# A change to a kernel

A Trainium2 kernel in raw Bass. Each change is traced through the code before it is run; then its result is given, and at the end why.

## The inputs

From the reference program:

~~~python
D_MODEL = 1024
BATCH = 1
SEQ = 512
DEPTH = 2
HEAD_DIM = 64
N_Q_HEADS = 8
N_KV_HEADS = 2
ATTN_WIDTH = N_Q_HEADS * HEAD_DIM
KV_WIDTH = N_KV_HEADS * HEAD_DIM
LRU_HEADS = 4
LRU_WIDTH = LRU_HEADS * HEAD_DIM
CONV_GROUPS = 4
CONV_WIDTH = CONV_GROUPS * HEAD_DIM
MIX_WIDTH = ATTN_WIDTH + LRU_WIDTH + CONV_WIDTH
IN_SPLITS = (ATTN_WIDTH, KV_WIDTH, KV_WIDTH, LRU_WIDTH, LRU_WIDTH, CONV_WIDTH, CONV_WIDTH, CONV_WIDTH)
IN_PROJ_WIDTH = sum(IN_SPLITS)
WINDOW = 128
BLOCK = 128
LRU_CONV_K = 4
SHORT_CONV_K = 3
LRU_C = 8.0
D_FF = ((8 * D_MODEL // 3 + 127) // 128) * 128
N_SUBLAYERS = 3
N_MOD = 3 * N_SUBLAYERS
EPS = 1e-6
NEG_INF = -1e30
GRID_W = 64
CTX_LEN = 256
N_MIXERS = 4
QBLOCK = 128
ROPE_BASE = 10000.0
LN_EPS = 1e-5
RMS_EPS = 1e-6
NEG_INF_2 = -1e30
DEEPNORM_ALPHA = (2.0 * DEPTH) ** 0.25
DEEPNORM_BETA = (8.0 * DEPTH) ** -0.25
MLA_HEADS = 16
MLA_NOPE_DIM = 64
MLA_ROPE_DIM = 32
MLA_V_DIM = 64
MLA_Q_LORA = 384
MLA_KV_LORA = 256
NA_HEADS = 16
NA_ROWS = 8
def setup_inputs(seed=0):
    out = dict(first_inputs(seed))
    for name, value in second_inputs(seed + 1).items():
        if name != "x":
            out[name + "_2"] = value
    return out
def setup_inputs(seed=0):
    import zlib
    import numpy as np
    out = dict(_drawn_inputs(seed))
    spreads = {}
    factors = {'attn_sinks': 2.971,
     'lru_gate_a_b': 8.0,
     'lru_gate_x_b': 8.0,
     'g_final': 2.831,
     'ctx_2': 5.454,
     'ada_b_2': 8.0,
     'ffn_conv_b_2': 37.583,
     'mla_q_norm_2': 8.0,
     'mla_kv_norm_2': 8.0,
     'mla_w_qb_2': 4.497,
     'na_rpb_2': 64.0}
    for name, (base, spread) in spreads.items():
        noise = np.random.default_rng([zlib.crc32(name.encode()), seed]).standard_normal(out[name].shape)
        drawn = base * np.exp(spread * noise) if base else spread * noise
        out[name] = jnp.asarray(drawn.astype(out[name].dtype))
    for name, factor in factors.items():
        out[name] = (out[name] * factor).astype(out[name].dtype)
    return out
~~~

## The kernel

This version passes the check below. Parts that the changes do not touch are left out, as marked.

~~~python
import numpy as np
import concourse.bass as bass
from concourse import mybir
F32 = mybir.dt.float32
F32R = mybir.dt.float32r
ACT = mybir.ActivationFunctionType
ALU = mybir.AluOpType
AX_X = mybir.AxisListType.X
ds = bass.ds
P = 128
D = 1024
S = 512
C = 256
KD = D // P
DEPTH = 2
FF = 2816
FC = FF // P
# ... lines 18 to 25 left out
NQ, HD = 8, 64
# ... lines 27 to 36 left out
PER = 4
# ... lines 38 to 40 left out
ROWS = S // GRID
# ... lines 42 to 45 left out
        self.at = {}
# ... lines 47 to 53 left out
        self.eng, self.sem, self.n = eng, sem, 0
# ... lines 55 to 62 left out
    def loop(self, count, per, body, unroll=0):
# ... lines 64 to 78 left out
    return [
        ("c", rows(a["c"], "a (k q) -> (a k) q")),
        ("c_2", rows(a["c_2"], "a (k q) -> (a k) q")),
        ("c_ctx", rows(a["c_ctx_2"], "(k q) -> k q")),
        ("b_mod", rows(a["b_mod"], "l (k q) -> (l k) q")),
        ("ada_b", rows(a["ada_b_2"], "l (k q) -> (l k) q")),
        ("g_norm", rows(a["g_norm"], "l s (k q) -> (l s k) q")),
        ("g_final", rows(a["g_final"], "(k q) -> k q")),
        ("ln1_g", rows(a["ln1_g_2"], "l (k q) -> (l k) q")),
        ("ln1_b", rows(a["ln1_b_2"], "l (k q) -> (l k) q")),
        ("ln2_g", rows(a["ln2_g_2"], "l (k q) -> (l k) q")),
        ("ln2_b", rows(a["ln2_b_2"], "l (k q) -> (l k) q")),
        ("fconv_w", rows(a["ffn_conv_w_2"], "l t (k q) -> (l t k) q")),
        ("fconv_b", rows(a["ffn_conv_b_2"], "l (k q) -> (l k) q")),
        ("lconv_w", rows(a["lru_conv_w"], "l t (k q) -> (l t k) q")),
        ("lconv_b", rows(a["lru_conv_b"], "l (k q) -> (l k) q")),
        ("gate_a_b", rows(a["lru_gate_a_b"], "l (k q) -> (l k) q")),
        ("gate_x_b", rows(a["lru_gate_x_b"], "l (k q) -> (l k) q")),
        ("lam", rows(a["lru_lambda"], "l (k q) -> (l k) q")),
        ("sconv_w", rows(a["sc_conv_w"], "l t (k q) -> (l t k) q")),
        ("q_norm", rows(a["mla_q_norm_2"], "l (k q) -> (l k) q")),
        ("kv_norm", rows(a["mla_kv_norm_2"], "l (k q) -> (l k) q")),
    ]
def weight_panels(w):
    return w.rearrange("(k p) n -> p k n", p=P)
def gu_step(w, half, norm_first, gemv=None, lanes=1, conv=None, N=S, ctx=False):
    k0, n = HALVES[half]
    wp = weight_panels(w)
    return dict(kind="gu", iters=n // 2, shapes=[(KD, 2 * P)] * 2, n=n, wait_h=norm_first, gemv=gemv, lanes=lanes, conv=conv, k0=k0, N=N, ctx=ctx,
                dma=lambda i, j: [(None, wp[:, :, ds((j if conv is None else 1 - j) * FF + k0 * P + (i * 2 if j else i) * (P if j else 2 * P), 2 * P)])],
                totals=dict(g_read=n // 2, product=n // 2, hid_hi=n // 2, hid_lo=n // 2,
                            g_affine=n // 2 if conv is not None else 0, g_conv=n // 2 if conv is not None else 0,
                            u_affine=n // 2 if conv is not None else 0,
                            **(dict(u_first=1, u_first_affine=1, first_product=1, first_hi=1, first_lo=1) if conv is not None else {})))
SUMS = {None: {}, "ln": {}, "square": dict(squared=KD, square_summed=1), "mean": dict(mean_summed=1)}
HT = S // 2
def tail_of(step):
    return [KD - 1] if step["kind"] == "dn" else [KD - 2, KD - 1]
def squares_before_tail(n):
    return dict(squared=KD - n, pre_summed=1)
def ctx_in_of(i, j):
    return ((0,), (1, 2), (3,), (4, 5), (6,), (7,), (), ())[2 * i + j]
def dn_step(w, half, gate, gemv=None, lanes=1, N=S, ctx=False, sums=None, turns_rows=False, ctx_in=None):
    k0, nk = HALVES[half]
    wp = weight_panels(w)
    return dict(kind="dn", iters=KD // 2, shapes=[(nk, P)] * 2, nk=nk, gate=gate, gemv=gemv, lanes=lanes, N=N, ctx=ctx, sums=sums, turns_rows=turns_rows, ctx_in=ctx_in,
                dma=lambda i, j: [(None, wp[:, k0:k0 + nk, ds(j * P + i * (2 * P), P)])],
                totals=dict(down0=KD // 2, down1=KD // 2, **(squares_before_tail(1) if sums == "square" else SUMS[sums]),
                            **(dict(hc_tr=KD // 2, hc_in=KD // 2) if turns_rows else {}), **(dict(h_full=KD, h_hi=KD, h_ready=KD) if ctx_in else {})))
def proj_step(dma, gate, ctx_gate=None, sums=None, order=tuple(range(KD))):
    return dict(kind="proj", iters=2, shapes=[(KD, 2 * P)] * 2, gate=gate, ctx_gate=ctx_gate, sums=sums, order=order, N=S, ctx=False,
                dma=dma, totals=dict(proj0=2, proj1=2, **(squares_before_tail(2) if sums == "square" else SUMS[sums])))
def mods_of(l):
    m, cm = (lambda k: 2 * G_ADA + l * 2 * ADA_PANELS + k * KD), (lambda k: CTX_COL + l * 2 * ADA_PANELS + k * KD)
    return mods_step(G_ADA + (l + 1) * ADA_PANELS, [(m(0), m(6), m(0)), (cm(0), cm(6), m(0))], None,
                     plus=[(m(1), None), (m(4), None), (cm(1), None), (cm(4), None)])
def plan_block2(a, col, last_dn):
    steps = []
    for l in range(DEPTH):
        m = lambda k: 2 * G_ADA + l * 2 * ADA_PANELS + k * KD
        cm = lambda k: CTX_COL + l * 2 * ADA_PANELS + k * KD
        wo = weight_panels((a["mla_w_o_2"] if l == 0 else a["na_w_o_2"])[0])
        w_gu, w_dn = a["ffn_w_in_2"][l], a["ffn_w_out_2"][l]
        conv = (col["fconv_w"] + l * 3 * 2 * FC, col["fconv_b"] + l * 2 * FC)
        ln = lambda n, p: col[f"ln{n}_{p}"] + l * KD
        if l == 0:
            steps += [rms_step((m(1), m(0)), last_dn, None, g=col["g_final"]),
                      mla_in_step(a), mla_step(a),
                      dict(kind="gather", ctx=True, totals=dict(h_hi=KD + 1, h_ready=1 + KD // 2, oc_low=KD // 2)),
                      dict(kind="alpha", ctx=True, totals={})]
        else:
            steps += [dict(na_step(a), before=steps[-1])]
        steps += [dict(proj_step(lambda i, j, wo=wo: [(None, wo[:, :, ds(j * 2 * P + i * (4 * P), 2 * P)])], m(2),
# ... lines 152 to 154 left out
        ln_c = [] if l else [dict(norm_step("ln_x", ln(1, "g"), ln(1, "b"), N=C, ctx=True, then=(cm(4), cm(3)), dst="c1"), inside=True)]
        steps += [gu_step(w_gu, 0, True, conv=conv), *ln_c, dict(dn_step(w_dn, 0, m(5)), inner=ln_c[0] if ln_c else None, update=ln_x1),
                  gu_step(w_gu, 1, False, conv=conv), dn_step(w_dn, 1, m(5), sums="ln" if l else "mean")]
        if l == 1:
            steps += [end_step(steps[-1], a["ln2_g_2"][l:l + 1, :], a["ln2_b_2"][l:l + 1, :])]
        else:
            m1, cm1 = (lambda k: m(k) + 2 * ADA_PANELS), (lambda k: cm(k) + 2 * ADA_PANELS)
            ln_x = dict(norm_step("ln_x", ln(2, "g"), ln(2, "b"), fused=True, then=(m1(1), m1(0))), inside=True)
            ln_x["totals"].update(r_made=1, x_scaled=KD)
            steps += [dict(gu_step(w_gu, 0, True, conv=conv, N=C, ctx=True), inner=ln_x), ln_x, dict(dn_step(w_dn, 0, cm(5), N=C, ctx=True), inner=ln_x),
                      gu_step(w_gu, 1, False, conv=conv, N=C, ctx=True),
                      dn_step(w_dn, 1, cm(5), N=C, ctx=True, sums="mean"),
                      dict(norm_step("ln_x", ln(2, "g"), ln(2, "b"), N=C, ctx=True, then=(cm1(1), cm1(0)), fused=True, dst="ch"), late=True)]
    return steps
def mla_in_step(a):
# ... lines 170 to 175 left out
    return dict(kind="mla_in", iters=1, shapes=[(KD, hi - lo) for lo, hi in spans] + [(KD, P)],
                dma=dma,
                totals=dict(low_out=4, low_sq=5, low_sum=2, low_dev=2, low_made=2, low_spread=2, low_full=5, low_hi=5, low_lo=5,
                            pe_rot=1, pe_key=1, rope_in=48))
def mla_step(a):
# ... lines 181 to 183 left out
    def dma(i, j):
        w, per, first, second = ((wq, DQ, NOPE, ROPE), (wkv, P, NOPE, HD))[j]
# ... lines 186 to 190 left out
    return dict(kind="mla", iters=n, shapes=[(3, PER * DQ), (2, PER * P)], dma=dma,
                totals=dict(fill_made=11 * n, fill_out=11 * n, q_rot=n,
# ... lines 193 to 200 left out
def na_step(a):
# ... lines 202 to 208 left out
    return dict(kind="na", iters=1, shapes=[(KD, 2 * P)] * len(NA_PANELS), dma=dma,
                totals=dict(fill_made=na_made(32), fill_out=33, bias_in0=PER // 2 * n * 16 * ROWS, bias_in1=PER // 2 * n * 16 * ROWS,
# ... lines 211 to 243 left out
def norm_step(mode, A, B=None, N=S, ctx=False, dst="h", then=None, fused=False):
# ... lines 245 to 253 left out
    if mode in ("rms_x", "ln_x"):
        tot.update(x_new=KD)
    if mode in ("rms_h", "mod_h") or then:
        tot.update(h_full=KD, h_hi=KD, h_ready=KD)
    return dict(kind="norm", mode=mode, A=A, B=B, N=N, ctx=ctx, dst=dst, then=then, fused=fused, totals=tot)
def rms_step(then, tail, mods, g=None):
    n = 0 if tail is None else len(tail_of(tail))
    tot = dict(deviation=2, r_made=2, r_spread=2, h_full=2 * KD, h_hi=2 * KD, h_ready=2 * KD)
# ... lines 262 to 265 left out
    return dict(kind="rms", then=then, tail=tail, mods=mods, g=g, totals=tot)
def ln_step(tail, A, B, then):
    tot = dict(half_used=1, half_added=1, mean_summed=2, centred=2 * KD, squared=2 * KD, square_summed=2, deviation=2, r_made=2, r_spread=2,
# ... lines 269 to 271 left out
    return dict(kind="ln", tail=tail, A=A, B=B, then=then, totals=tot)
def end_step(tail, g, b):
    return dict(kind="end", tail=tail, affine=(g, b),
                totals=dict(half_used=1, half_added=1, row_tr=8, row_copied=8, mean_made=2, row_squared=4, deviation=2, o_out=4, affine_in=32))
def mods_step(need, lo, hi, plus=(), half=()):
    return dict(kind="mods", need=need, spans=[(lo, hi, lo)] if isinstance(lo, int) else lo, plus=plus, half=half, totals={})
def plan_block1(a, col):
    steps = [dict(kind="prologue", gemvs=range(PROLOGUE), totals=dict(c_turned=1, row_tile=7, row_col=7, x_tr=KD, x_in=KD, c_act=1, rows_squared=4, vector_done=len(BY_VECTOR) - 1))]
# ... lines 280 to 285 left out
        before = steps[-1] if l else None
# ... lines 287 to 310 left out
def mixer_step(a, l):
# ... lines 312 to 323 left out
    return dict(kind="mixer", iters=1, shapes=[(KD, 2 * P)] * 8, dma=dma, l=l, w=a["w_in"][l],
                totals=dict(in_evac=13, mix_fill=5, lconv=2, gates_mm=2, gates_r=2, gates_i=2, lru_t=1, lru_m=1, lru_q=1, lru_a=1, lru_s=1, v_turned=1, v_in=1,
# ... lines 326 to 336 left out
def build(nc, a, out):
    rows = vector_rows(a)
    col, at = {}, 0
# ... lines 340 to 345 left out
    PLAN = plan_block1(a, col)
    PLAN = PLAN + plan_block2(a, col, PLAN[-1])
    ctx_panels = []
    n_panels, n_gemvs, group_first, raw_count, raw_user = 0, 0, [], [0] * 4, [None] * 4
    for st in PLAN:
# ... lines 351 to 384 left out
    streams = [st for st in PLAN if st["shapes"]]
    for before, st in zip(streams, streams[1:]):
        st["cols_before"] = before["kind"] == "gu" and before["conv"] is not None
    for st, following in zip(streams, streams[1:] + [None]):
        st["following"] = following
    for before, st in zip(PLAN, PLAN[1:]):
        st["pre"] = before if before["kind"] in ("rms", "ln") else None
    totals = Counts()
    for st in PLAN:
# ... lines 394 to 409 left out
    h_hi = sb("h_hi", [P, KD * S], F32R)
    h_lo = sb("h_lo", [P, KD * S], F32R)
    raw = sb("raw", [P, 2, 2048])
    w_hi = sb("w_hi", [P, 2, 2048], F32R)
    w_lo = sb("w_lo", [P, 2, 2048], F32R)
# ... lines 415 to 418 left out
    hid_hi = sb("hid_hi", [P, 12 * S], F32R)
    hid_lo = sb("hid_lo", [P, 12 * S], F32R)
# ... lines 421 to 523 left out
    ps_all = nc.alloc_psum_tensor("ps_all", [P, 8, S], F32)
    ps_g, ps_u, ps_d = ps_all[:, 0:2, :], ps_all[:, 2:4, :], ps_all[:, 4:6, :]
# ... lines 526 to 543 left out
    sem = {n: nc.alloc_semaphore(n) for n in names}
# ... lines 545 to 554 left out
    def proj_rows(st, k, s=slice(0, S)):
# ... lines 556 to 566 left out
    def tail_bank(t, k, h):
        bank = (5, 4)[h] if t["kind"] == "dn" else (2, 4)[h] + k - (KD - 2)
# ... lines 569 to 571 left out
    def w_view(t, slot, shape):
        nk, n = shape
        return t[:, slot, 0:nk * n].rearrange("p (k n) -> p k n", n=n)
    def ahead(st, i, j, last):
        per = len(st["shapes"])
# ... lines 577 to 604 left out
        per = 16 * sum(st["n_dma"][j % 2::2])
# ... lines 606 to 610 left out
    def _(sp):
        def load_panel(st, i, j):
# ... lines 613 to 615 left out
                sp.wait_ge(sem["panel_used"], ctx_first)
            elif in_parts(st):
                sp.wait_ge(sem["w_split_lo"], st["raw_at"][i, j][2] + 1)
            elif isinstance(i, int) and i == 0 and j < 2:
                if st["p0"]:
                    sp.wait_ge(sem["w_split_lo"], st["raw_before"][j] + 1)
            else:
                sp.wait_ge(sem["w_split_lo"], number(st, i, j) - 1)
# ... lines 624 to 656 left out
        for st in PLAN:
# ... lines 658 to 668 left out
            elif st["kind"] == "mixer":
# ... lines 670 to 675 left out
                for m, name in enumerate(("lru_gate_a_w", "lru_gate_x_w")):
                    for h in range(4):
# ... lines 678 to 681 left out
                        sp.dma_start(gate_w[q:q + HD, m, h // 2, q:q + HD], a[name][l, h]).then_inc(sem["misc_in"], 16)
# ... lines 683 to 691 left out
            elif st["kind"] == "na":
# ... lines 693 to 708 left out
                sp.wait_ge(sem["product"], b["product"])
# ... lines 710 to 730 left out
                sp.wait_ge(sem["panel_used"], st["tail"]["p0"])
# ... lines 732 to 769 left out
    def _(pool):
# ... lines 771 to 775 left out
        def split_lo(target):
# ... lines 777 to 779 left out
            if in_parts(st):
                pool.wait_ge(sem["w_part_hi"], number(st, i, j) + 1 - ctx_first)
                nc.gpsimd.tensor_tensor(part_view(w_lo, st, j, 0), raw_part(st, i, j, 0), part_view(w_hi, st, j, 0).bitcast(F32), ALU.subtract).then_inc(sem["w_part_lo"], 1)
                pool.wait_ge(sem["w_split_hi"], number(st, i, j) + 1)
                nc.gpsimd.tensor_tensor(part_view(w_lo, st, j, 1), raw_part(st, i, j, 1), part_view(w_hi, st, j, 1).bitcast(F32), ALU.subtract).then_inc(sem["w_split_lo"], 1)
# ... lines 785 to 792 left out
            ins.then_inc(sem["w_split_lo"], 1)
        def h_low(b, n, k, N, full, to):
            hi, lo = to
            pool.wait_ge(sem["h_hi"], b["h_hi"] + n + 1)
# ... lines 797 to 800 left out
        for st in PLAN:
# ... lines 802 to 811 left out
                    pool.wait_ge(sem["h_hi"], b["h_hi"] + n + 1)
# ... lines 813 to 889 left out
            nc.scalar.activation(h_hi[:, half(k, h)], scaled[:, n % 2, :], ACT.Identity, bias=modc[:, c0:c0 + 1]).then_inc(sem["h_hi"], 1)
# ... lines 891 to 917 left out
            nc.scalar.activation(h_hi[:, half(k, h)], scaled[:, n % 2, :], ACT.Identity, bias=lbs_col[:, k:k + 1]).then_inc(sem["h_hi"], 1)
# ... lines 919 to 963 left out
    def mixer_act(st, b, act, split_hi):
# ... lines 965 to 967 left out
            act.wait_ge(sem["panel_used"], st["p0"] + j + 1)
# ... lines 969 to 978 left out
                act.wait_ge(sem["panel_used"], st["p0"] + j + 1)
# ... lines 980 to 999 left out
        def first_copy(h):
# ... lines 1001 to 1003 left out
            nc.scalar.activation(att_t[:, h % 2, :, 0:HD], ps_d[:, 0, :].rearrange("p (t q) -> p t q", q=HD), ACT.Copy).then_inc(sem["at_pt0"], 1)
# ... lines 1005 to 1014 left out
            nc.scalar.activation(mix_rows(k)[0], mixed(k), ACT.Copy).then_inc(sem["h_hi"], 1)
# ... lines 1016 to 1078 left out
            act.wait_ge(sem["panel_used"], st["p0"] + j + 1)
# ... lines 1080 to 1087 left out
        act.wait_ge(sem["panel_used"], st["p0"] + 4)
# ... lines 1089 to 1106 left out
    def mla_act(st, b, act, split_hi):
# ... lines 1108 to 1111 left out
                act.wait_ge(sem["panel_used"], st["p0"] + 2 * i + 2)
# ... lines 1113 to 1147 left out
        def copy(u, g):
# ... lines 1149 to 1153 left out
            nc.scalar.activation(half_t(n, g, 0, t), ps_all[:, 4, 0:t * HD].rearrange("p (t q) -> p t q", q=HD), ACT.Copy).then_inc(sem["copied0"], 1)
# ... lines 1155 to 1161 left out
            act.wait_ge(sem["panel_used"], st["p0"] + 2 * PASSES)
            act.wait_ge(sem["s_kept"], b["s_kept"] + 2 * k + 1)
            nc.scalar.activation(lat_hi[:, k * S:(k + 1) * S], o_lat[:, k, :], ACT.Copy).then_inc(sem["h_hi"], 1)
        for name, bank in (("q_rope", 2), ("q_even", 0), ("q_ctx_even", 3), ("k_even", 6), ("k_ctx_even", 4)):
# ... lines 1166 to 1168 left out
        for name, bank in (("v_first", 7), ("v_second", 5), ("v_ctx", 6)):
# ... lines 1170 to 1187 left out
    def na_act(st, b, act, split_hi):
# ... lines 1189 to 1194 left out
                act.wait_ge(sem["panel_used"], st["p0"] + na_panel(parts[-1]) + 1)
# ... lines 1196 to 1223 left out
        def copy(u):
# ... lines 1225 to 1227 left out
            nc.scalar.activation(half_nt(u, 0), ps_all[:, 4, :].rearrange("p (u q) -> p u q", q=HD), ACT.Copy).then_inc(sem["copied0"], 1)
# ... lines 1229 to 1234 left out
            nc.scalar.activation(h_hi[:, k * S:(k + 1) * S], on_lat[:, k, :], ACT.Copy).then_inc(sem["h_hi"], 1)
        for f, bank in enumerate(NA_BANKS):
# ... lines 1237 to 1257 left out
    def _(act):
        ch = Chain(act, sem["act_chain"])
        def split_first(target):
# ... lines 1261 to 1264 left out
                act.wait_ge(sem["panel_used"], n - 1)
            else:
                act.wait_ge(sem["part_used"], n - 1 - ctx_first)
            nc.scalar.activation(part_view(w_hi, st, j, 0), raw_part(st, i, j, 0), ACT.Copy).then_inc(sem["w_part_hi"], 1)
        def split_second(target):
            st, i, j = target
            act.wait_ge(sem["panel_used"], number(st, i, j) - 1)
            nc.scalar.activation(part_view(w_hi, st, j, 1), raw_part(st, i, j, 1), ACT.Copy).then_inc(sem["w_split_hi"], 1)
# ... lines 1273 to 1282 left out
                act.wait_ge(sem["panel_used"], number(st, i, j) - 1)
# ... lines 1284 to 1291 left out
                    act.wait_ge(sem["panel_used"], number(st, i, j) - 1)
# ... lines 1293 to 1307 left out
            nc.scalar.activation(h_hi[:, k * S:(k + 1) * S], full_t[:, k % 2, :], ACT.Identity, bias=lbs_col[:, k:k + 1]).then_inc(sem["h_hi"], 1)
# ... lines 1309 to 1314 left out
            nc.scalar.activation(dst_of(st)[0][:, k * N:(k + 1) * N], full_t[:, k % 2, 0:N], ACT.Copy).then_inc(sem["h_hi"], 1)
        for st in PLAN:
# ... lines 1317 to 1319 left out
            if st["kind"] == "prologue":
                act.wait_ge(sem["c_turned"], 1)
                nc.scalar.activation(c_col[:, :], ps_u[:, 0, 0:3 * KD], ACT.Silu).then_inc(sem["c_act"], 1)
                def x_copy(k):
                    act.wait_ge(sem["x_tr"], k + 1)
                    nc.scalar.activation(x[:, k * S:(k + 1) * S], ps_g[:, k % 2, :], ACT.Copy).then_inc(sem["x_in"], 1)
# ... lines 1326 to 1361 left out
                        nc.scalar.activation(dst_of(st)[0][:, k * N:(k + 1) * N], full_t[:, k % 2, 0:N], ACT.Copy).then_inc(sem["h_hi"], 1)
# ... lines 1363 to 1368 left out
            elif st["kind"] == "gu":
# ... lines 1370 to 1372 left out
                def high_first(i):
                    act.wait_ge(sem["first_product"], b["first_product"] + 1)
                    nc.scalar.activation(hid_hi[:, ds(i * (2 * N), N)], prod_t[:, 0, 0:N], ACT.Copy).then_inc(sem["first_hi"], 1)
                def high_second(i):
                    act.wait_ge(sem["product"], pr + i + 1)
                    nc.scalar.activation(hid_hi[:, ds(i * (2 * N) + N, N)], prod_t[:, 1, 0:N], ACT.Copy).then_inc(sem["hid_hi"], 1)
                def high(i):
                    act.wait_ge(sem["product"], pr + i + 1)
                    nc.scalar.activation(hid_hi[:, ds(i * (2 * N), 2 * N)].rearrange("p (c n) -> p c n", c=2), prod_t[:, :, 0:N],
                                         ACT.Copy).then_inc(sem["hid_hi"], 1)
                def one(i, last):
# ... lines 1384 to 1391 left out
                    act.wait_ge(sem["panel_used"], p0 + i * 2 + 1)
                    act.wait_ge(sem["product"], pr + i)
                    if st["conv"] is None:
                        nc.scalar.activation(gate_t[:, :, 0:N], ps_g[:, :, 0:N], ACT.Silu).then_inc(sem["g_read"], 1)
                        split_hi(ahead(st, i, 1, last))
                    else:
# ... lines 1398 to 1404 left out
                        nc.scalar.activation(gate_t[:, :, 0:N], gate_t[:, :, 0:N], ACT.Silu).then_inc(sem["g_read"], 1)
                        if inner and isinstance(i, int) and i == 1:
                            norm_deviation(inner)
                        if last:
# ... lines 1409 to 1412 left out
                            act.wait_ge(sem["hid_lo"], hl + i)
                            affine(0).then_inc(sem["u_first_affine"], 1)
                            high_first(i)
                            act.wait_ge(sem["panel_used"], p0 + i * 2 + 2)
# ... lines 1417 to 1424 left out
                        act.wait_ge(sem["panel_used"], p0 + i * 2 + 2)
                        act.wait_ge(sem["hid_lo"], hl + i)
# ... lines 1427 to 1439 left out
            elif st["kind"] in ("dn", "proj"):
# ... lines 1441 to 1444 left out
                def one(i, last):
                    for j in range(len(st["shapes"])):
# ... lines 1447 to 1461 left out
                            nc.scalar.activation(c0_hi[:, k * C:(k + 1) * C], ctx_t[:, k % 2, :], ACT.Copy).then_inc(sem["h_hi"], 1)
                        if turns_rows and j and isinstance(i, int) and i == 0:
                            for k in range(KD // 2):
                                act.wait_ge(sem["hc_tr"], b["hc_tr"] + k + 1)
                                nc.scalar.activation(hc[:, 2 * k * C:(2 * k + 2) * C], ps_all[:, k, :], ACT.Copy).then_inc(sem["hc_in"], 1)
# ... lines 1467 to 1490 left out
                nc.scalar.activation(lat_hi[:, (KD - 1) * S:KD * S], o_lat[:, KD - 1, :], ACT.Copy).then_inc(sem["h_hi"], 1)
                for k in range(KD):
                    nc.scalar.activation(oc_hi[:, k * C:(k + 1) * C], o_ctx[:, k, :], ACT.Copy).then_inc(sem["h_hi"], 1)
    def mixer_pe(st, b, pe, triple, first_panel):
        def weights(j):
            pe.wait_ge(sem["w_split_lo"], st["p0"] + j + 1)
            return [w_view(t, j % 2, st["shapes"][j]) for t in (w_hi, w_lo)]
        def rows_of(o, j, c):
            whi, wlo = weights(j)
# ... lines 1500 to 1515 left out
            rows_of(ps_all[:, 2 + f % 2, :], j, c).then_inc(sem["panel_used" if c else "mix_fill"], 1)
# ... lines 1517 to 1564 left out
        first_panel(st, [ps_g[:, c, :] for c in range(2)]).then_inc(sem["panel_used"], 1)
        rows_of(ps_u[:, 0, :], 1, 0)
        rows_of(ps_u[:, 1, :], 1, 1).then_inc(sem["panel_used"], 1)
# ... lines 1568 to 1573 left out
        rows_of(ps_g[:, 1, :], 2, 1).then_inc(sem["panel_used"], 1)
# ... lines 1575 to 1587 left out
    def mla_in_pe(st, b, pe, triple, first_panel, sum_half, spread_half):
# ... lines 1589 to 1602 left out
        for j in range(4):
            pe.wait_ge(sem["w_split_lo"], st["p0"] + j + 1)
            if j >= 2:
                pe.wait_ge(sem["low_out"], b["low_out"] + j - 1)
            whi, wlo = (w_view(t, j % 2, st["shapes"][j]) for t in (w_hi, w_lo))
            if j == 0:
                pe.wait_ge(sem["h_ready"], st["pre"]["base"]["h_ready"])
# ... lines 1610 to 1617 left out
                first_panel(st, [bank for bank, c0, c1, c in plans[j]]).then_inc(sem["panel_used"], 1)
# ... lines 1619 to 1633 left out
            ins.then_inc(sem["panel_used"], 1)
# ... lines 1635 to 1638 left out
    def proj_part(st, pe, triple, c, k):
        whi, wlo = (w_view(t, 0, st["shapes"][0]) for t in (w_hi, w_lo))
        cc = slice(c * P, (c + 1) * P)
        return triple(ps_all[:, FILL_BANKS[c], :], whi[:, k, cc], wlo[:, k, cc], *proj_rows(st, k), k == 0, k == KD - 1)
    def mla_pe(st, b, pe, triple):
        lows = lambda k, s: [t[:, k, s] for t in (low_hi, low_lo)]
        lat, ctx_s = slice(C, T), slice(0, C)
        p0 = st["p0"]
        def chunk(o, j, cc, s, by_row=False):
            whi, wlo = (w_view(t, j, st["shapes"][j]) for t in (w_hi, w_lo))
# ... lines 1649 to 1654 left out
        def tile_of_values(o, t):
            whi, wlo = (w_view(w, 1, st["shapes"][1]) for w in (w_hi, w_lo))
# ... lines 1657 to 1661 left out
        def fill(i, name, bank):
# ... lines 1663 to 1666 left out
            if name == "q_rope":
                pe.wait_ge(sem["w_split_lo"], p0 + 2 * i + 1)
# ... lines 1669 to 1677 left out
            elif name in ("k_even", "k_odd"):
                if name == "k_even":
                    pe.wait_ge(sem["w_split_lo"], p0 + 2 * i + 2)
# ... lines 1681 to 1684 left out
                chunk(ps[:, 0:C], 0, cols(1), ctx_s).then_inc(sem["panel_used"], 1)
# ... lines 1686 to 1690 left out
            ins.then_inc(sem["panel_used" if name == "k_odd" else "fill_made"], 1)
# ... lines 1692 to 1720 left out
        def turn(u, g):
# ... lines 1722 to 1726 left out
            for t in range(blocks):
                for kh in range(2):
                    for qh in range(2):
                        rows_, keys_ = slice(qh * HD, (qh + 1) * HD), slice(kh * HD, (kh + 1) * HD)
# ... lines 1731 to 1763 left out
        for u in range(U):
# ... lines 1765 to 1779 left out
            for c, k in LAT_FILLS.get(u, ()):
                pe.wait_ge(sem["fill_out"], b["fill_out"] + outs_upto(PASSES - 1, "k_odd"))
                pe.wait_ge(sem["w_split_lo"], st["following"]["p0"] + 1)
# ... lines 1783 to 1788 left out
    def na_pe(st, b, pe, triple, sum_squares):
        p0 = st["p0"]
        def fill(f, bank):
# ... lines 1792 to 1794 left out
            for m, part in enumerate(parts):
                panel = na_panel(part)
                pe.wait_ge(sem["w_split_lo"], p0 + panel + 1)
                whi, wlo = (w_view(t, panel % 2, st["shapes"][panel]) for t in (w_hi, w_lo))
# ... lines 1799 to 1814 left out
                    ins.then_inc(sem["panel_used"], 1)
# ... lines 1816 to 1835 left out
        def turn(u):
# ... lines 1837 to 1839 left out
            for g in range(2):
                for t in range(4):
                    for kh in range(2):
                        for qh in range(2):
                            rows_, keys_ = slice(qh * HD, (qh + 1) * HD), slice(kh * HD, (kh + 1) * HD)
# ... lines 1845 to 1863 left out
        for f, bank in enumerate(NA_BANKS):
# ... lines 1865 to 1873 left out
        for u in range(NA_ALL):
# ... lines 1875 to 1879 left out
            for c, k in NA_PROJ.get(u, ()):
                pe.wait_ge(sem["fill_out"], b["fill_out"] + 33)
                pe.wait_ge(sem["w_split_lo"], st["following"]["p0"] + 1)
# ... lines 1883 to 1891 left out
    def _(pe):
# ... lines 1893 to 1909 left out
        def turn_rows(b):
            pe.wait_ge(sem["c_rows_in"], 16)
            pe.wait_ge(sem["product"], b["product"])
# ... lines 1913 to 1918 left out
        def prologue_pe(st):
# ... lines 1920 to 1935 left out
            nc.tensor.transpose(ps_u[:, 0, 0:3 * KD], c_in[:, :], ident[0:3 * KD, 0:3 * KD]).then_inc(sem["c_turned"], 1)
# ... lines 1937 to 1956 left out
        def sums_of(st, b, i, name, last=False):
# ... lines 1958 to 1987 left out
        def sum_half(st, h):
# ... lines 1989 to 1992 left out
            for m, k in enumerate([0] + ks):
# ... lines 1994 to 2004 left out
        def rms_pe(st):
# ... lines 2006 to 2009 left out
            pe.wait_ge(sem["w_split_lo"], last + 1)
            name = tail_name(tail)
            pe.wait_ge(sem[f"{name}1"], b[f"{name}1"] - 1)
            whi, wlo = (w_view(t, 1, tail["shapes"][1]) for t in (w_hi, w_lo))
# ... lines 2014 to 2017 left out
            for h in range(2):
                if h and dn:
                    pe.wait_ge(sem["down0"], b["down0"])
                for n, k in enumerate(order):
                    m = [t[:, half(k, h)] for t in (hid_hi, hid_lo)] if dn else mix_rows(k, slice(h * HT, (h + 1) * HT))
                    for c, out_k in enumerate(outs):
                        cc = slice(c * P, (c + 1) * P)
                        ins = triple(tail_bank(tail, out_k, h), whi[:, k, cc], wlo[:, k, cc], *m, n == 0, n == len(order) - 1)
# ... lines 2026 to 2031 left out
                ins.then_inc(sem["panel_used" if h else "half_used"], 1)
        def ln_pe(st):
# ... lines 2034 to 2036 left out
            pe.wait_ge(sem["w_split_lo"], last + 1)
# ... lines 2038 to 2041 left out
            whi, wlo = (w_view(t, 1, tail["shapes"][1]) for t in (w_hi, w_lo))
            for h in range(2):
                if h:
                    pe.wait_ge(sem["proj0"], b["proj0"])
                for c in range(2):
                    cc = slice(c * P, (c + 1) * P)
                    for k in range(KD):
                        m = proj_rows(tail, k, slice(h * HT, (h + 1) * HT))
                        ins = triple(ps_all[:, (2, 4)[h], c * HT:(c + 1) * HT], whi[:, k, cc], wlo[:, k, cc], *m, k == 0, k == KD - 1)
# ... lines 2051 to 2065 left out
                ins.then_inc(sem["panel_used" if h and tail["ctx_gate"] is None else "half_used"], 1)
# ... lines 2067 to 2071 left out
        def end_pe(st):
# ... lines 2073 to 2076 left out
            pe.wait_ge(sem["w_split_lo"], tail["p0"] + 2 * tail["iters"])
# ... lines 2078 to 2082 left out
            whi, wlo = (w_view(t, 1, tail["shapes"][1]) for t in (w_hi, w_lo))
            for h in range(2):
                for k in range(nk):
                    m = [t[:, half(k, h)] for t in (hid_hi, hid_lo)]
                    ins = triple(ps_all[:, 2 + h, 0:HT], whi[:, k, :], wlo[:, k, :], *m, k == 0, k == nk - 1)
# ... lines 2088 to 2097 left out
                ins.then_inc(sem["panel_used" if h else "half_used"], 1)
# ... lines 2099 to 2101 left out
        def ln_squares(st, h):
# ... lines 2103 to 2106 left out
            for t in range(2):
                for q in range(2):
                    tok = slice(h * HT + t * P + q * HD, h * HT + t * P + (q + 1) * HD)
                    for k in range(KD):
                        ins = nc.tensor.matmul(ln_stats[h][q * HD:(q + 1) * HD, t:t + 1], squares[:, k, tok], mean_m[:, 0:1], start=(k == 0), stop=(k == KD - 1))
# ... lines 2112 to 2117 left out
        def first_panel(st, banks, j=0):
            pre = st["pre"]
            nb = pre["base"]
            whi, wlo = (w_view(t, j, st["shapes"][j]) for t in (w_hi, w_lo))
            for h in range(2):
                for k in range(KD):
                    n = h * KD + k
                    mhi, mlo = (t[:, half(k, h)] for t in (h_hi, h_lo))
                    outs = [b_[:, h * HT:(h + 1) * HT] for b_ in banks]
                    pe.wait_ge(sem["h_hi"], nb["h_hi"] + n + 1)
                    for c, o in enumerate(outs):
                        cc = slice(c * P, (c + 1) * P)
                        nc.tensor.matmul(o, whi[:, k, cc], mhi, start=(k == 0), stop=False)
                        nc.tensor.matmul(o, wlo[:, k, cc], mhi, start=False, stop=False)
                    if pre["kind"] == "ln" and pre["tail"]["ctx_gate"] is not None and h == 0:
                        tail_hi, tail_lo = (w_view(t, 1, pre["tail"]["shapes"][1]) for t in (w_hi, w_lo))
                        for c, kk in CTX_TAIL[k]:
                            cc, ctx = slice(c * P, (c + 1) * P), [t[:, kk * C:(kk + 1) * C] for t in (oc_hi, oc_lo)]
                            ins = triple(ps_mod[:, c * C:(c + 1) * C], tail_hi[:, kk, cc], tail_lo[:, kk, cc], *ctx, kk == 0, kk == KD - 1)
                        if (1, KD - 1) in CTX_TAIL[k]:
                            ins.then_inc(sem["panel_used"], 1)
                    pe.wait_ge(sem["h_ready"], nb["h_ready"] + n + 1)
                    for c, o in enumerate(outs):
                        ins = nc.tensor.matmul(o, whi[:, k, c * P:(c + 1) * P], mlo, start=False, stop=(k == KD - 1))
                    if pre["kind"] == "ln":
                        if n == KD - 4:
                            ln_squares(pre, 1)
                        if n == KD - 2:
                            ln_spread(pre, 1)
                        continue
                    if pre["tail"] and st["kind"] != "mla_in" and n == 1:
                        sum_half(pre, 1)
                    if pre["tail"] and st["kind"] != "mla_in" and n == 4:
                        spread_half(pre, 1)
            return ins
        def triple(o, whi, wlo, mhi, mlo, first, last):
            nc.tensor.matmul(o, whi, mhi, start=first, stop=False)
            nc.tensor.matmul(o, whi, mlo, start=False, stop=False)
            return nc.tensor.matmul(o, wlo, mhi, start=False, stop=last)
        pe.wait_ge(sem["consts"], 4)
        for st in PLAN:
            b = st["base"]
            kind = st["kind"]
            if kind == "prologue":
                prologue_pe(st)
            elif kind == "rms":
                rms_pe(st)
            elif kind == "ln":
                ln_pe(st)
            elif kind == "end":
                end_pe(st)
            elif kind == "norm" and (st.get("late") or st.get("inside")):
                continue
            elif kind == "norm" and st["mode"] != "mod_h":
                if "mean_summed" in st["totals"]:
                    sum_means(st)
                if st["mode"] == "ln_x":
                    pe.wait_ge(sem["centred"], b["centred"] + KD)
                if "squared" in st["totals"]:
                    sum_squares(st)
# ... lines 2178 to 2184 stand in the diff
                        else:
                            pe.wait_ge(sem["w_split_lo"], p0 + i * 2 + j + 1)
                        if st is streams[2]:
                            pe.wait_ge(sem["hc_in"], KD // 2)
                        read = ("g_read", "product")[j]
                        pe.wait_ge(sem[read], b[read] + i)
                        whi, wlo = (w_view(t, j, st["shapes"][j]) for t in (w_hi, w_lo))
                        if st["pre"] and isinstance(i, int) and i == 0 and j == 0:
                            first_panel(st, [bank[:, c, :] for c in range(2)]).then_inc(sem["panel_used"], 1)
                            continue
                        if st["conv"] is not None and last and j == 1:
                            for c in range(2):
                                cc = slice(c * P, (c + 1) * P)
                                for k in range(KD):
                                    if st["ctx"] and k == KD // 2:
                                        if c:
                                            ins.then_inc(sem["part_used"], 1)
                                        else:
                                            pe.wait_ge(sem["w_split_lo"], p0 + i * 2 + j + 1)
                                    m = [t[:, k * N:(k + 1) * N] for t in ((c1_hi, c1_lo) if st["ctx"] else (h_hi, h_lo))]
                                    ins = triple(bank[:, c, 0:N], whi[:, k, cc], wlo[:, k, cc], *m, k == 0, k == KD - 1)
                                ins.then_inc(sem["panel_used" if c else "u_first"], 1)
                            continue
                        for k in range(KD):
                            if st["wait_h"] and j == 0 and not st["pre"]:
                                pe.wait_ge(sem["h_ready"], b["h_ready"] - KD + k + 1)
                            if st["ctx"] and k == KD // 2:
                                ins.then_inc(sem["part_used"], 1)
                                pe.wait_ge(sem["w_split_lo"], p0 + i * 2 + j + 1)
                            m = [t[:, k * N:(k + 1) * N] for t in ((c1_hi, c1_lo) if st["ctx"] else (h_hi, h_lo))]
                            for c in range(2):
                                cc = slice(c * P, (c + 1) * P)
                                ins = triple(bank[:, c, 0:N], whi[:, k, cc], wlo[:, k, cc], *m, k == 0, k == KD - 1)
                        ins.then_inc(sem["panel_used"], 1)
                        if inner and j == 1 and isinstance(i, int) and i == 0:
                            pe.wait_ge(sem["centred"], inner["base"]["centred"] + KD)
                            sum_squares(inner)
                if st["pre"] and st["conv"] is not None:
# ... lines 2223 to 2226 left out
                elif st["pre"]:
# ... lines 2228 to 2234 left out
            elif kind == "dn":
                N, p0, nk = st["N"], st["p0"], st["nk"]
                inner = st.get("inner")
                def first_two():
                    views = [[w_view(t, j, st["shapes"][j]) for t in (w_hi, w_lo)] for j in range(2)]
                    def row(j, k):
                        whi, wlo = views[j]
                        m = [t[:, k * N:(k + 1) * N] for t in (hid_hi, hid_lo)]
                        return triple(ps_d[:, j, 0:N], whi[:, k, :], wlo[:, k, :], *m, k == 0, k == nk - 1)
                    for j in range(2):
                        pe.wait_ge(sem["w_part_lo"], p0 + j + 1 - ctx_first)
                        pe.wait_ge(sem[f"down{j}"], b[f"down{j}"])
                        for k in range(nk - 2 if j == 0 else nk // 2):
                            if j == 0 and k % 2 == 0:
                                pe.wait_ge(sem["hid_lo"], b["hid_lo"] - (nk - k) // 2 + 1)
                            if j == 0 and k == nk // 2:
                                pe.wait_ge(sem["w_split_lo"], p0 + 1)
# ... lines 2252 to 2256 left out
                    pe.wait_ge(sem["hid_lo"], b["hid_lo"])
                    row(0, nk - 1).then_inc(sem["panel_used"], 1)
                    pe.wait_ge(sem["w_split_lo"], p0 + 2)
                    for k in range(nk // 2, nk):
                        ins = row(1, k)
                    ins.then_inc(sem["panel_used"], 1)
                def one(i, last):
                    if st["ctx"] and isinstance(i, int) and i == 0:
                        first_two()
                        return
                    for j in range(2):
                        if st["ctx"]:
                            pe.wait_ge(sem["w_part_lo"], p0 + i * 2 + j + 1 - ctx_first)
                        else:
                            pe.wait_ge(sem["w_split_lo"], p0 + i * 2 + j + 1)
                        pe.wait_ge(sem[f"down{j}"], b[f"down{j}"] + i)
                        whi, wlo = (w_view(t, j, st["shapes"][j]) for t in (w_hi, w_lo))
                        for k in range(nk):
                            if j == 0 and k % 2 == 0:
                                if st["cols_before"] and k == nk - 2:
                                    pe.wait_ge(sem["first_lo"], b["first_lo"])
                                else:
                                    pe.wait_ge(sem["hid_lo"], b["hid_lo"] - (nk - k) // 2 + 1)
                            elif j == 0 and st["cols_before"] and k == nk - 1:
                                pe.wait_ge(sem["hid_lo"], b["hid_lo"])
                            if st["ctx"] and k == nk // 2:
                                ins.then_inc(sem["part_used"], 1)
                                pe.wait_ge(sem["w_split_lo"], p0 + i * 2 + j + 1)
                            m = [t[:, k * N:(k + 1) * N] for t in (hid_hi, hid_lo)]
                            ins = triple(ps_d[:, j, 0:N], whi[:, k, :], wlo[:, k, :], *m, k == 0, k == nk - 1)
                        ins.then_inc(sem["panel_used"], 1)
# ... lines 2288 to 2292 left out
                    if st["turns_rows"] and isinstance(i, int) and i == 0:
# ... lines 2294 to 2308 left out
            elif kind == "proj":
                p0 = st["p0"]
                def one(i):
                    for j, bank in enumerate((ps_g, ps_u)):
                        pe.wait_ge(sem["w_split_lo"], p0 + i * 2 + j + 1)
                        pe.wait_ge(sem[f"proj{j}"], b[f"proj{j}"] + i)
                        whi, wlo = (w_view(t, j, st["shapes"][j]) for t in (w_hi, w_lo))
                        tail = st["sums"] == "ln" and i == 1 and j == 1
                        for n, k in enumerate(() if tail else st["order"]):
# ... lines 2318 to 2324 left out
                            for c in range(2):
                                if i == 0 and j == 0 and (c, k) in st.get("filled", ()):
                                    continue
                                cc = slice(c * P, (c + 1) * P)
                                ins = triple(proj_bank(st, i, j, c), whi[:, k, cc], wlo[:, k, cc], *m, n == 0, n == KD - 1)
                        if tail and st["ctx_gate"] is not None:
                            break
                        if st["ctx_gate"] is not None:
                            for c in range(2):
                                cc = slice(c * P, (c + 1) * P)
                                for k in range(KD):
# ... lines 2336 to 2339 left out
                                    ins = triple(ps_d[:, j, c * C:(c + 1) * C], whi[:, k, cc], wlo[:, k, cc], *m, k == 0, k == KD - 1)
                        ins.then_inc(sem["panel_used"], 1)
# ... lines 2342 to 2377 left out
                dve.wait_ge(sem["panel_used"], tail["p0"] + 2 * tail["iters"])
# ... lines 2379 to 2397 left out
            dve.wait_ge(sem["h_hi"], b["h_hi"] + n + 1)
# ... lines 2399 to 2435 left out
                dve.wait_ge(sem["panel_used"], tail["p0"] + 4)
# ... lines 2437 to 2461 left out
            dve.wait_ge(sem["h_hi"], b["h_hi"] + n + 1)
# ... lines 2463 to 2470 left out
            dve.wait_ge(sem["panel_used"], tail["p0"] + 4)
# ... lines 2472 to 2500 left out
                dve.wait_ge(sem["panel_used"], tail["p0"] + 2 * tail["iters"])
# ... lines 2502 to 2539 left out
        ins = nc.vector.tensor_tensor(squares[:, 0, :], squares[:, 0, :], squares[:, k, :], ALU.add)
# ... lines 2541 to 2544 left out
    def mixer_dve(st, b, dve, ch):
# ... lines 2546 to 2580 left out
        def soften(u):
# ... lines 2582 to 2590 left out
            if nh == 0:
                ch.step(V.scalar_tensor_tensor(a_[:, :, 0, P:2 * P], s_[:, :, 0, P:2 * P], HD ** -0.5, bias[:, :, P:2 * P], ALU.mult, ALU.add))
                V.scalar_tensor_tensor(a_[:, :, 1, :], s_[:, :, 1, :], HD ** -0.5, bias, ALU.mult, ALU.add).then_inc(sem["at_s_read"], 1)
# ... lines 2594 to 2596 left out
            else:
                ch.step(V.scalar_tensor_tensor(a_[:, :, 0, :], s_[:, :, 0, :], HD ** -0.5, bias, ALU.mult, ALU.add))
                V.scalar_tensor_tensor(a_[:, :, 1, :], s_[:, :, 1, :], HD ** -0.5, bias, ALU.mult, ALU.add).then_inc(sem["at_s_read"], 1)
# ... lines 2600 to 2611 left out
        def copy(h):
# ... lines 2613 to 2615 left out
            V.tensor_copy(att_t[:, h % 2, :, HD:P], ps_d[:, 1, :].rearrange("p (t q) -> p t q", q=HD)).then_inc(sem["at_pt1"], 1)
# ... lines 2617 to 2652 left out
            dve.wait_ge(sem["h_hi"], b["h_hi"] + n + 1)
# ... lines 2654 to 2682 left out
    def last_columns(st, b, i, dve, ch):
# ... lines 2684 to 2688 left out
        def low(c):
            dve.wait_ge(sem[made[c][2]], upto(made[c][2]))
            cols = slice(i * (2 * N) + c * N, i * (2 * N) + (c + 1) * N)
            V.tensor_tensor(hid_lo[:, cols], prod_t[:, c, 0:N], hid_hi[:, cols].bitcast(F32), ALU.subtract).then_inc(sem[made[c][3]], 1)
        for c in range(2):
            affine, product = made[c][:2]
# ... lines 2695 to 2697 left out
            if c == 0:
                dve.wait_ge(sem["g_read"], b["g_read"] + i + 1)
            V.tensor_tensor(prod_t[:, c, 0:N], gate_t[:, c, 0:N], prod_t[:, c, 0:N], ALU.mult).then_inc(sem[product], 1)
# ... lines 2701 to 2723 left out
    def mla_dve(st, b, dve, ch):
# ... lines 2725 to 2741 left out
        def copy(u, g):
# ... lines 2743 to 2747 left out
            V.tensor_copy(half_t(n, g, 1, t), ps_all[:, 5, 0:t * HD].rearrange("p (t q) -> p t q", q=HD)).then_inc(sem["copied1"], 1)
# ... lines 2749 to 2771 left out
    def na_dve(st, b, dve, ch):
# ... lines 2773 to 2788 left out
        def copy(n):
# ... lines 2790 to 2792 left out
            V.tensor_copy(half_nt(n, 1), ps_all[:, 5, :].rearrange("p (u q) -> p u q", q=HD)).then_inc(sem["copied1"], 1)
# ... lines 2794 to 2796 left out
        for u in range(NA_ALL):
# ... lines 2798 to 2802 left out
            if u >= NA_ALL - 2:
                k = KD - NA_ALL + u
                dve.wait_ge(sem["h_hi"], b["h_hi"] + k + 1)
                V.tensor_tensor(h_lo[:, k * S:(k + 1) * S], on_lat[:, k, :], h_hi[:, k * S:(k + 1) * S].bitcast(F32), ALU.subtract).then_inc(sem["na_low"], 1)
    @block.vector
    def _(dve):
# ... lines 2809 to 2904 left out
        for st in PLAN:
# ... lines 2906 to 2961 left out
            elif kind == "gu":
                N, p0, hh, inner = st["N"], st["p0"], b["hid_hi"], st.get("inner")
                per_g, start = gemv_steps(st), list(n_gemv)
                def one(i, last):
# ... lines 2966 to 2971 left out
                    dve.wait_ge(sem["g_read"], b["g_read"] + i + 1)
                    dve.wait_ge(sem["panel_used"], p0 + i * 2 + 2)
                    dve.wait_ge(sem["hid_hi"], hh + i)
                    other = ps_u[:, :, 0:N] if st["conv"] is None else prod_t[:, :, 0:N]
                    nc.vector.tensor_tensor(prod_t[:, :, 0:N], gate_t[:, :, 0:N], other, ALU.mult).then_inc(sem["product"], 1)
                    dve.wait_ge(sem["hid_hi"], hh + i + 1)
                    w = ds(i * (2 * N), 2 * N)
                    nc.vector.tensor_tensor(hid_lo[:, w].rearrange("p (c n) -> p c n", c=2), prod_t[:, :, 0:N],
                                            hid_hi[:, w].rearrange("p (c n) -> p c n", c=2).bitcast(F32), ALU.subtract).then_inc(sem["hid_lo"], 1)
# ... lines 2981 to 3127 left out
~~~

## The check

Each version is built for the chip and then run in the instruction-level simulator with its race detector on. The run must end, and the outputs must be finite and agree with the reference within bounds. A version can fail by a data race, a semaphore race, a deadlock, NaN or inf, wrong values, a read of memory that it has not written, or a refusal by the build. The simulator fills memory that was never written with NaN and refuses most reads of bytes that still belong to an earlier tile.

## Change 1, to the kernel above

~~~diff
--- before.py
+++ after.py
@@ -2178,7 +2178,31 @@
             elif kind == "gu":
                 N, p0 = st["N"], st["p0"]
                 inner = st.get("inner")
+                def by_row_halves(i):
+                    views = [[w_view(t, j, st["shapes"][j]) for t in (w_hi, w_lo)] for j in range(2)]
+                    rows_ = [slice(t * HD, (t + 1) * HD) for t in range(2)]
+                    if st is streams[2]:
+                        pe.wait_ge(sem["hc_in"], KD // 2)
+                    for swapped in range(2):
+                        for j, bank in enumerate((ps_g, ps_u)):
+                            if not swapped:
+                                read = ("g_read", "product")[j]
+                                pe.wait_ge(sem["w_split_lo"], p0 + i * 2 + j + 1)
+                                pe.wait_ge(sem[read], b[read] + i)
+                            whi, wlo = views[j]
+                            for k in range(KD):
+                                mhi, mlo = (t[:, k * N:(k + 1) * N] for t in (h_hi, h_lo))
+                                for n, (wt, m) in enumerate(((whi, mhi), (whi, mlo), (wlo, mhi))):
+                                    for t in range(2):
+                                        c = 1 - t if swapped else t
+                                        ins = nc.tensor.matmul(bank[:, c, 0:N], wt[rows_[t], k, c * P:(c + 1) * P], m[rows_[t], :],
+                                                               start=(swapped == 0 and k == 0 and n == 0), stop=(swapped == 1 and k == KD - 1 and n == 2))
+                            if swapped:
+                                ins.then_inc(sem["panel_used"], 1)
                 def one(i, last):
+                    if st["conv"] is None and not (st["pre"] and isinstance(i, int) and i == 0):
+                        by_row_halves(i)
+                        return
                     for j, bank in enumerate((ps_g, ps_u)):
                         if st["ctx"]:
                             pe.wait_ge(sem["w_part_lo"], p0 + i * 2 + j + 1 - ctx_first)
~~~

### Trace

**Step 1. The diff.**
- Hunk 1a adds `by_row_halves(i)` to the PE's `gu` branch. It reads `w_hi`/`w_lo` slots 0 and 1 and `h_hi`/`h_lo`, and writes `ps_g` (banks 0, 1) and `ps_u` (banks 2, 3). It waits on `hc_in`, `w_split_lo`, `g_read` and `product`, and increments `panel_used`. Each matmul now contracts 64 partitions, `rows_[t]` = 0:64 or 64:128.
- Hunk 1b makes `one` call it and return when `st["conv"] is None`, except on the `pre` trip with i = 0.

**Step 2. Which steps take the new path, and which waits are bypassed.**
Every `gu_step` in `plan_block2` passes `conv=conv`, so only block 1 steps can qualify; their construction is left out. The defaults are `N=S`, `ctx=False`. The bypassed code includes `if st["wait_h"] and j == 0 and not st["pre"]: pe.wait_ge(sem["h_ready"], ...)`. `pre` is set when the step before has kind `rms` or `ln`; for such a step trip 0 still runs `first_panel`, which waits on `h_hi` and `h_ready` up to n + 1 = 16 before later trips read `h_hi`/`h_lo`. Whether block 1 has a `wait_h` step without `pre` is decided in lines left out. The `ctx` branches need `ctx=True`, and `inner` is set only on a conv step in the printed plan. The `hc_in` wait is kept.

**Step 3. Operands.**
`wt[rows_[t], k, c*P:(c+1)*P]` is [64, 128], `m[rows_[t], :]` is [64, 512], and the output `bank[:, c, 0:N]` is [128, 512] fp32, exactly one 2 KiB bank. Both SBUF operands start at partition 0 for t = 0 and at 64 for t = 1. The Trainium skill, "TensorE: Matmul & The Clock Gate", gives the row tile position as the operands' start partition, at 0/32/64/96, so both are legal, and t = 0 and t = 1 are different row tiles. No new memory is allocated.

**Step 4. Arithmetic and flags.**
For `ps_g`, pass `swapped == 0` has c = t: bank 0 gets rows 0:64 with weight columns 0:128, bank 1 gets rows 64:128 with columns 128:256. Pass `swapped == 1` has c = 1 − t: bank 1 gets rows 0:64 with columns 128:256, bank 0 gets rows 64:128 with columns 0:128. Each bank thus sums both halves over k = 0..7 and the three terms of `triple`. `start` is true at swapped 0, k 0, n 0 for both t, once per bank. Between a bank's two passes only the other pair's banks receive a `start`, and a start clears the bits of its own bank only, so the partial sums stay. `stop` falls once per bank, at swapped 1, k 7, n 2. The sums equal the old ones up to order of addition.

**Step 5. Semaphore counts, and whether the new order can deadlock.**
Per trip the order is g pass 0, u pass 0, g pass 1 (increment), u pass 1 (increment): two increments of `panel_used`, as before. The first increment now needs both panels. Trip 0: PE waits `w_split_lo ≥ p0+1`, `g_read ≥ b`, then `w_split_lo ≥ p0+2`, `product ≥ b`. The split of panel n waits `panel_used ≥ number − 1`; for panel p0+1 that is p0, reached by the previous step. Trip 1: ACT waits `panel_used ≥ p0+1`, runs Silu, then `split_hi(ahead(st, i, 1, last))`. If that names panel p0+3, it needs `panel_used ≥ p0+2`, which PE gives at the end of trip 0 with no wait in pass 1. PE then waits `w_split_lo ≥ p0+4` and `product ≥ b+1`; DVE's product needs `g_read ≥ b+1` and `panel_used ≥ p0+2`, both met. The last trip has the same shape, handing the following step's panels over at p0+2i+1 and p0+2i+2. The body of `ahead` and the ACT lines 1384 to 1391 are left out. On the printed lines no cycle forms.

**Step 6. Cross-engine order.**
Increment p0+2i+1 sits on the last matmul of g pass 1. All slot 0 reads and all writes to banks 0 and 1 precede it in program order, and matmuls start and end in program order on TensorE. ACT then reads banks 0, 1 while PE writes banks 2, 3: separate banks. Slot 1 is released at p0+2i+2, after its last read. The first write to banks 0, 1 in trip i follows `g_read ≥ b+i`, and the first to banks 2, 3 follows `product ≥ b+i`, and on `streams[2]` both also follow the `hc_in` wait, so the earlier readers are done.

**Step 7. Two row tiles into one bank: what orders them?**
Neighbouring matmuls (t = 0, t = 1) go to different banks, so the pairs that overlap most closely do not collide. The question is each bank over the whole trip. Bank 0 is written by row tile 0 for 24 matmuls in g pass 0, last at k 7, n 2. Next come one matmul into bank 1 and the 48 matmuls of u pass 0. Then g pass 1 writes bank 1 from row tile 0 and bank 0 from row tile 64, on all four quadrants. The waits are under `if not swapped:` and the increments under `if swapped:`, so no pass 0 matmul carries an increment and no wait stands before pass 1. The waits before u pass 0, on `w_split_lo ≥ p0+2i+2` and `product ≥ b+i`, come from Pool and DVE work that depends on earlier trips, not on this trip's g pass 0.

The Trainium skill, "PSUM — Partial Sum Buffer", states that different row tiles cannot access one bank at the same time, that software must synchronise them, and that such writes raise a collision. Start and end in program order do not mean one matmul ends before a later one starts. The 48 intervening matmuls give distance in time, and they occupy both row groups, but distance is not a semaphore edge. The same holds for banks 1, 2 and 3. At the step's entry, earlier full-array writes to these banks are separated through the readers' semaphores, so the exposed pair lies inside the trip.

**Step 8. Weighing.**
Shapes, flags, sums and counts close. The dropped `h_ready` wait and the split order rest partly on omitted lines and show no fault in what is printed. The one open finding is step 7: every bank receives accumulating writes from two row tiles with only queue order between them, on every trip of the new path, independent of schedule. The case for a pass is that 48 in-order matmuls separate the pair, which a detector might accept as ordering. The rule asks for software synchronisation and none is present, so the forecast is a PSUM bank conflict, first met at the opening matmul of g pass 1, where row tile 0 writes bank 1 after row tile 64 wrote it.

Verdict before the run: it fails with a data race (chance of passing: 33 in 100).

### Result

The version failed with a data race.

~~~text
PsumBankConflict: PSUM bank conflict (core 0): PE WRITE(ps_all) and the earlier PE WRITE(ps_all) both use PSUM bank 1, partitions 0-31, and nothing orders them: the earlier instruction is PE instruction #316 and engine PE is only synchronized with PE instructions through #268. PSUM collision: two Tensor Engine matmuls from different row tiles (stationary operands at SBUF partitions 64 and 0, tiling mode 64x128) write the same PSUM bank quadrant (partitions 0-127 and 0-127) without ordering. The PE array runs different row tiles of one tiling mode concurrently; on trn2 this is NRT error 1004 (PSUM_COLLISION) at 4 or more fp32 columns per matmul and silently wrong sums at 1-2 columns.
Prior Instruction I-7899 :  PE Matmult out=[dt.float32@ps_all_set+512:[[4096, 128], [1, 512]]] in=[dt.float32r@h_hi_51_set+265728:[[4096, 64], [1, 512]], dt.float32r@w_lo_55_set+264064:[[4096, 64], [1, 128]]] start_tensor_calc=False stop_tensor_calc=False tile_size=(64, 128) tile_position=(64, 0) 
Current Instruction I-7952 :  PE Matmult out=[dt.float32@ps_all_set+512:[[4096, 128], [1, 512]]] in=[dt.float32r@h_hi_51_set:[[4096, 64], [1, 512]], dt.float32r@w_hi_54_set+128:[[4096, 64], [1, 128]]] start_tensor_calc=False stop_tensor_calc=False tile_size=(64, 128) tile_position=(0, 0) 
~~~

## Trying a fix

Step 7 found this fault. The bank 1 write of I-7899 (row tile 64) closes g pass 0, as PE #316; I-7952 (row tile 0) opens g pass 1 on bank 1, while PE is synchronized only through #268. A completion count between the passes must join them.

~~~diff
--- before.py
+++ after.py
@@ -388,6 +388,11 @@
     for st, following in zip(streams, streams[1:] + [None]):
         st["following"] = following
+    row_turns = 0
     for before, st in zip(PLAN, PLAN[1:]):
         st["pre"] = before if before["kind"] in ("rms", "ln") else None
+        if st["kind"] == "gu" and st["conv"] is None:
+            skipped = 1 if st["pre"] else 0
+            st["row_turn"] = row_turns + 1 - skipped
+            row_turns += st["iters"] - skipped
     totals = Counts()
     for st in PLAN:
@@ -542,5 +547,5 @@
                                      "consts", "act_chain", "dve_chain", "pool_chain", "stored", "table_in", "table_zero", "wide_in",
                                      "part_used", "w_part_hi", "w_part_lo"})
-    sem = {n: nc.alloc_semaphore(n) for n in names}
+    sem = {n: nc.alloc_semaphore(n) for n in [*names, "row_turned"]}
     def layer_of(g):
         return ("w_mod", g // MOD_PANELS) if g < G_ADA else ("ada_w_2", (g - G_ADA) // ADA_PANELS)
@@ -2185,4 +2190,6 @@
                         pe.wait_ge(sem["hc_in"], KD // 2)
                     for swapped in range(2):
+                        if swapped:
+                            pe.wait_ge(sem["row_turned"], st["row_turn"] + i)
                         for j, bank in enumerate((ps_g, ps_u)):
                             if not swapped:
@@ -2200,4 +2207,6 @@
                             if swapped:
                                 ins.then_inc(sem["panel_used"], 1)
+                            elif j:
+                                ins.then_inc(sem["row_turned"], 1)
                 def one(i, last):
                     if st["conv"] is None and not (st["pre"] and isinstance(i, int) and i == 0):
~~~

The last matmul of u pass 0 now counts row_turned, and PE waits for it before g pass 1. Matmuls finish in order, so all four banks are quiet when the row tiles swap. The wait follows its own increment and cannot deadlock if the count is right; trip 0 after an rms or ln step is left out of it. Risks are one more semaphore, a loop in left-out lines that counts differently, and the dropped h_ready wait, which this fault may have hidden. Chance of passing: 82 in 100.

The patched version passed the check.

The pass confirms that the wait on `row_turned` orders the two row tiles and that the counts from `st["iters"]` fit the left-out loops; the patched version was not run on a chip. The patch cures the fault. It gives up one overlap per trip: g pass 1 cannot start until u pass 0 has completed. An increment at the end of each pass 0 group would wait for less.

## Why change 1 failed

The Trainium skill, "PSUM — Partial Sum Buffer", decides the case: different row tiles may not use one bank at once, and software must synchronise them. Before the change each of these matmuls contracted all 128 partitions, so no bank changed row tile and queue order was enough.

On a chip an actual overlap gives status 1004 at 512 columns; whether writes 48 matmuls apart overlap is not run.

The trace in hindsight. The forecast was right. Step 7 decided it, and step 8 named the opening matmul of g pass 1. The result settles the doubt of step 8: 48 in-order matmuls do not count as ordering. Step 2 says that `inner` is set only on a conv step; that holds among `gu` steps, but the printed plan also sets it on `dn` steps, which the change does not touch. Step 5 lists the wait `panel_used ≥ p0+1` under trip 1, but it is ACT's wait at i = 0; at i = 1 the line `p0 + i * 2 + 1` gives p0+3. No cycle follows from this. Steps 2 and 5 rested on left-out lines (block 1's `gu_step` calls, `ahead`, part of ACT's trip). The patched version keeps the same pass order and the same bypass of the `h_ready` wait, so neither raised a fault in the simulator, and the sums of step 4 agreed with the reference there.

To carry over. When a change splits a matmul's contraction into row tiles, list for each PSUM bank and quadrant which row tiles write it. Check that at each switch between row tiles of one tiling mode PE waits for the completion of the earlier tile's last matmul, or of a later matmul, or has an explicit drain. The wait may be on that matmul's own semaphore, or on one that another engine increments after waiting for it, as `g_read` and `product` do between trips. Program order and intervening matmuls are not that wait.
